# A change to a kernel

A Trainium2 kernel in raw Bass. Each change is traced through the code before it is run; then its result is given, and at the end why.

## The inputs

From the reference program:

~~~python
D_MODEL = 1024
BATCH = 1
SEQ = 1024
DEPTH = 2
N_HEADS_A = 8
HEAD_DIM = 64
WIDTH_A = N_HEADS_A * HEAD_DIM
N_IDX_HEADS = 8
IDX_DIM = 32
TOPK_MAX = 256
Q_BLOCK = 128
IDX_SCALE = (N_IDX_HEADS ** -0.5) * (IDX_DIM ** -0.5)
N_GROUPS_B = 8
GROUP_DIM_B = 64
WIDTH_B = N_GROUPS_B * GROUP_DIM_B
CHUNK = 128
IN_SPLITS = (WIDTH_A, HEAD_DIM, HEAD_DIM, N_IDX_HEADS * IDX_DIM, IDX_DIM, N_IDX_HEADS, WIDTH_B, WIDTH_B)
IN_WIDTH = WIDTH_A + 2 * HEAD_DIM + N_IDX_HEADS * IDX_DIM + IDX_DIM + N_IDX_HEADS + 2 * WIDTH_B
CONV_WIDTH = 31
D_FF = 4 * D_MODEL
ROPE_THETA = 10000.0
EPS = 1e-6
N_EVEN = (DEPTH + 1) // 2
N_ODD = DEPTH // 2
kernel_name = "hybrid_dsa_gmlp_conformer_block"
_drawn_inputs = setup_inputs
def setup_inputs(seed: int = 0) -> dict:
    key = jax.random.key(seed)
    ks = jax.random.split(key, 24)
    f32 = jnp.float32
    nrm = lambda k, shape, scale: jax.random.normal(k, shape, f32) * scale
    gain = lambda k, shape: 1.0 + 0.05 * jax.random.normal(k, shape, f32)
    x = jax.random.normal(ks[0], (BATCH, SEQ, D_MODEL), f32)
    offs = jax.random.randint(ks[1], (BATCH, 1), 0, 1024, dtype=jnp.int32)
    positions = (offs + jnp.arange(SEQ, dtype=jnp.int32)[None, :]).astype(jnp.int32)
    return {
        "x": x,
        "positions": positions,
        "ev_g_norm": gain(ks[2], (N_EVEN, D_MODEL)),
        "ev_w_in": nrm(ks[3], (N_EVEN, D_MODEL, IN_WIDTH), D_MODEL ** -0.5),
        "ev_g_q": gain(ks[4], (N_EVEN, HEAD_DIM)),
        "ev_g_k": gain(ks[5], (N_EVEN, HEAD_DIM)),
        "ev_g_kidx": gain(ks[6], (N_EVEN, IDX_DIM)),
        "ev_g_vb": gain(ks[7], (N_EVEN, WIDTH_B)),
        "ev_w_s": nrm(ks[8], (N_EVEN, N_GROUPS_B, CHUNK, CHUNK), 0.5 * CHUNK ** -0.5),
        "ev_b_s": 1.0 + nrm(ks[9], (N_EVEN, N_GROUPS_B, CHUNK), 0.05),
        "ev_w_out": nrm(ks[10], (N_EVEN, WIDTH_A + WIDTH_B, D_MODEL), (WIDTH_A + WIDTH_B) ** -0.5),
        "od_g_norm": gain(ks[11], (N_ODD, D_MODEL)),
        "od_w_pw1": nrm(ks[12], (N_ODD, D_MODEL, 2 * D_MODEL), D_MODEL ** -0.5),
        "od_w_dw": nrm(ks[13], (N_ODD, CONV_WIDTH, D_MODEL), CONV_WIDTH ** -0.5),
        "od_b_dw": nrm(ks[14], (N_ODD, D_MODEL), 0.01),
        "od_g_conv": gain(ks[15], (N_ODD, D_MODEL)),
        "od_w_pw2": nrm(ks[16], (N_ODD, D_MODEL, D_MODEL), D_MODEL ** -0.5),
        "ff_g_norm": gain(ks[17], (DEPTH, D_MODEL)),
        "ff_w1": nrm(ks[18], (DEPTH, D_MODEL, D_FF), D_MODEL ** -0.5),
        "ff_w2": nrm(ks[19], (DEPTH, D_FF, D_MODEL), 0.5 * D_FF ** -0.5),
    }
def setup_inputs(seed=0):
    import zlib
    import numpy as np
    out = dict(_drawn_inputs(seed))
    spreads = {}
    factors = {'ev_g_q': 8.0,
     'ev_g_k': 8.0,
     'ev_g_kidx': 5.064,
     'ev_g_vb': 7.143,
     'od_b_dw': 6.855,
     'ev_b_s': 4.107,
     'od_g_norm': 3.249,
     'od_g_conv': 3.043}
    for name, (base, spread) in spreads.items():
        noise = np.random.default_rng([zlib.crc32(name.encode()), seed]).standard_normal(out[name].shape)
        drawn = base * np.exp(spread * noise) if base else spread * noise
        out[name] = __import__('jax').numpy.asarray(drawn.astype(out[name].dtype))
    for name, factor in factors.items():
        out[name] = (out[name] * factor).astype(out[name].dtype)
    return out
~~~

## The kernel

This version passes the check below. Parts that the changes do not touch are left out, as marked.

~~~python
from contextlib import ExitStack
import numpy as np
import concourse.bass as bass
from concourse import mybir
ALU = mybir.AluOpType
ACT = mybir.ActivationFunctionType
F32 = mybir.dt.float32
F32R = mybir.dt.float32r
I32 = mybir.dt.int32
AX_X = mybir.AxisListType.X
P = 128
SEQ = 1024
D = 1024
KT = D // P
HALF = 512
HT = HALF // P
HEADS, HD = 8, 64
# ... lines 18 to 20 left out
GROUPS, GD = 8, 64
IDX_SCALE = (IH ** -0.5) * (ID ** -0.5)
CONV = 31
EPS = 1e-6
# ... lines 25 to 42 left out
FIRST = {}
# ... lines 44 to 62 left out
LATE = 6
# ... lines 64 to 91 left out
    first = 32 * half if half or a <= HEADS else HEADS
# ... lines 93 to 97 left out
    first = 32 * half if half or a <= HEADS + 1 else HEADS
# ... lines 99 to 105 left out
    first = sum(n for at, n in LOGIT_PLAN.items() if at < s)
# ... lines 107 to 117 left out
        for _, _, kind, t in events(s):
            if kind in ("k", "qi"):
                groups += [(kind, t, g) for g in range(1 + (kind == "qi"))]
    for half in range(2):
# ... lines 122 to 140 left out
UPS = {("ff0", 0): 0, ("ff0", 1): 32, ("ff1", 0): 64, ("ff1", 1): 64 + 8 * SOLO}
# ... lines 142 to 178 left out
CREDIT = 2
# ... lines 180 to 216 left out
def build(nc, x_t, positions, inv_freq, weights, gains, g_head, g_vb, w_s, b_s, w_dw, out_t):
    with ExitStack() as ctx:
        base = (nc.sbuf_base + 31) // 32 * 32
        def put(name, at, shape, dt=F32):
            size = int(np.prod(shape[1:])) * 4
            return nc.alloc_sbuf_tensor_at(name, shape, dt, offset=base + at), at + size
        KB = 1024
        h_buf, _ = put("h_buf", 0, [P, 2, KT, HALF], F32R)
        hid_buf, _ = put("hid_buf", 32 * KB, [P, 2, KT, HALF], F32R)
        first_p, _ = put("first_p", 32 * KB, [P, 2, KT, HALF])
        w_buf, _ = put("w_buf", 64 * KB, [P, 2, KT, HALF], F32R)
        raw, _ = put("raw", 96 * KB, [P, 2, KT, P])
        xt0, _ = put("xt0", 104 * KB, [P, KT, HALF])
        xt1, _ = put("xt1", 120 * KB, [P, KT, HALF])
# ... lines 231 to 237 left out
        pos_i, _ = put("pos_i", at_pos, [P, 8], I32)
# ... lines 239 to 241 left out
        for half in range(2):
# ... lines 243 to 249 left out
        q_tok, _ = put("q_tok", 120 * KB, [P, 8, HEADS, HD])
        x_in, _ = put("x_in", 120 * KB, [P, KT, HALF])
# ... lines 252 to 256 left out
        assert a <= 32 * KB
        k_t, a = put("k_t", 136 * KB, [P, SEQ], F32R)
# ... lines 259 to 267 left out
        early, _ = put("early", a, [P, 2, KT, P])
        qi_t6, _ = put("qi_t6", a, [P, IH, P], F32R)
        qi_t7, _ = put("qi_t7", 120 * KB, [P, IH, P], F32R)
        late_tmp, _ = put("late_tmp", 124 * KB, [P, 2, HALF])
        b_tok, a = put("b_tok", a, [P, 8, HALF])
        y_buf, c = put("y_buf", 136 * KB, [P, KT, CONV - 1 + HALF])
        c_buf, c = put("c_buf", c, [P, KT, HALF])
# ... lines 275 to 280 stand in the diff
        gain, a = put("gain", a, [P, 6, KT])
        gh, at_half = put("gh", a, [P, HD + 2 * KH])
        minus_half, end_half = put("minus_half", at_half, [P, HEADS])
        wdw, a = put("wdw", a, [P, KT, CONV])
        assert end_half <= a
# ... lines 286 to 291 stand in the diff
        qi_t1, _ = put("qi_t1", at_sums, [P, IH, P], F32R)
        qi_t = [None, None, qi_t0, qi_t1, qi_t0, qi_t1, qi_t6, qi_t7]
# ... lines 294 to 298 left out
        late_rope, _ = put("late_rope", a, [P, HALF])
        gvb, a = put("gvb", a, [P, HALF])
        end_z = a
# ... lines 302 to 313 stand in the diff
        rms_kept, _ = put("rms_kept", a, [P, HALF])
        b_f32, _ = put("b_f32", 0, [P, 2, KT, HALF])
        pair_hid, _ = put("pair_hid", 32 * KB, [P, 2, KT, HALF])
        h_second, _ = put("h_second", 136 * KB, [P, KT, HALF])
        h_first, at = put("h_first", 136 * KB + KT * (CONV - 1 + HALF) * 4, [P, KT, HALF])
        b_kept, at = put("b_kept", at, [P, 4, HALF])
        w_more, at = put("w_more", at_t_ring, [P, 2, 2, 4, P])
        w_sum, _ = put("w_sum", at, [P, 2, 2, 4, P])
        w_kept, _ = put("w_kept", at_sums, [P, 2, 2, 4, P])
        q_t1 = nc.alloc_sbuf_tensor_at("q_t1", [P, HEADS, P], F32R, offset=base + at_t_ring)
# ... lines 324 to 330 stand in the diff
            return (tap_early if n < sum(PW1_POOL) else u_ring)[:, n % 2]
        def gflat(g, k):
            return gain[:, g, bass.ds(k, 1)]
        psum = nc.alloc_psum_tensor("psum", [P, 8, HALF], F32)
        pos_f = small[:, 0:8]
        r_tok = small[:, 8:16]
        st_v, st_y, st_a = small[:, 16:20], small[:, 20:24], small[:, 24:28]
# ... lines 338 to 340 left out
        r_inv = small[:, 64:72]
# ... lines 342 to 350 left out
        def sem(name):
            return ctx.enter_context(nc.semaphore(name))
# ... lines 353 to 370 left out
        prep_sq = sem("prep_sq")
        prep_lo = sem("prep_lo")
# ... lines 373 to 379 stand in the diff
        z_sq = sem("z_sq")
        r_up = sem("r_up")
# ... lines 382 to 402 left out
        hid_lo = sem("hid_lo")
# ... lines 404 to 408 left out
        conv_sum = sem("conv_sum")
# ... lines 410 to 440 left out
        PREPS = ["z0", "z1", "ff0_0", "pw1_0", "ff0_1", "pw1_1", "ff1_0", "ff1_1"]
# ... lines 442 to 449 stand in the diff
        def name_of(stage, half):
# ... lines 451 to 455 left out
        def slot(buf, a, n):
# ... lines 457 to 463 left out
        def logits_of(a, n):
            if a < 32:
                return psum[:, logit_banks(a), 0:n]
            return psum[:, logit_banks(a):logit_banks(a) + 2, :].rearrange("p b n -> p (b n)")[:, 0:n]
# ... lines 468 to 523 left out
        def _(sp):
            def unit(w, block_index, slot):
                sp.wait_ge(lo_up, w - 1)
                sp.dma_start(raw[:, slot], weights[block_index]).then_inc(landed[slot], 16)
            def x_tile(half, k):
                if half and k == 0:
                    sp.wait_ge(prep_lo, KT)
# ... lines 531 to 603 left out
            for n, (m, block_index, late) in enumerate(W_LOADS):
# ... lines 605 to 607 left out
                elif n < W_SLOTS:
                    sp.wait_ge(hid_lo, CREDIT + HIDDEN)
# ... lines 610 to 625 left out
        def _(pe):
# ... lines 627 to 630 left out
            def sums_by_token(sums, bank=7):
                for j in range(HT):
# ... lines 633 to 641 stand in the diff
                    pe.wait_ge(tr_read, n - 2)
                    done = [at for at in CATS if at <= n - 3]
                    if done:
                        pe.wait_ge(cat_lo, len(done))
                for dst, src in parts(psum[:, 4 + n % 3, :]):
                    tr = nc.tensor.transpose(dst, src, ident[:])
                tr.then_inc(tr_up, 1)
            pe.wait_ge(consts_up, CONSTS)
            nc.tensor.matmul(psum[:, 6, 0:P], ones[:], tri[:], start=True, stop=True).then_inc(far_up, 1)
            def project(s):
# ... lines 652 to 667 left out
                for k in range(KT):
                    if c == KV and j == 0:
                        pe.wait_ge(prep_lo, half * KT + k + 1)
                    mm = products(acc, h_buf[:, 0, k, j * P:(j + 1) * P], h_buf[:, 1, k, j * P:(j + 1) * P],
                                  wb[:, 0, k, 0:n], wb[:, 1, k, 0:n], k == 0, k == KT - 1)
                    if k == KT - 1:
                        mm.then_inc(z_up, 1)
# ... lines 675 to 699 left out
            def spatial(t):
# ... lines 701 to 705 left out
                for g in range(GROUPS):
                    mm = nc.tensor.matmul(psum[:, 7, g * GD:(g + 1) * GD], ws[:, g, :], qz[:, g * GD:(g + 1) * GD],
                                          start=True, stop=True)
                mm.then_inc(spat_up, 1)
            def sums_of_x(half):
                pe.wait_ge(prep_sum, KT * (half + 1))
# ... lines 712 to 735 left out
            def scores(a):
# ... lines 737 to 754 left out
                for c0 in range(0, P * (t + 1), HALF):
# ... lines 756 to 758 left out
                    mm = nc.tensor.matmul(dst, turned_queries(t)[:, h, :], k_lo_t[:, c0:c1], start=False, stop=t >= 2)
                if t < 2:
                    if a == 0:
                        pe.wait_ge(tri_made, 1)
                    mm = nc.tensor.matmul(dst[:, t * P:(t + 1) * P], ident[:], tri_up[:], start=False, stop=True)
                mm.then_inc(qk_up, 1)
# ... lines 765 to 771 left out
            def values(a):
# ... lines 773 to 778 left out
                for b in range(t + 1):
                    mm = nc.tensor.matmul(psum[:, 7, h * HD:(h + 1) * HD], slot(pt_buf, a, P * (t + 1))[:, b * P:(b + 1) * P],
                                          v_tok[:, b, :], start=(b == 0), stop=(b == t))
                mm.then_inc(pv_up, 1)
            def attention_slot(a, half=0):
# ... lines 784 to 793 left out
                    turn_probs(turned_at(half, a))
                if summed_at(half, a) is not None:
# ... lines 796 to 801 stand in the diff
                for k in range(4, KT):
                    products(psum[:, slot, :], w_buf[:, 0, k, cols], w_buf[:, 1, k, cols],
                             hid_buf[:, 0, k, :], hid_buf[:, 1, k, :], k == 4, False)
            def attention(half):
# ... lines 806 to 810 left out
                        pe.wait_ge(qk_masked, end)
                        gated_half(first, 0)
# ... lines 813 to 819 stand in the diff
                for k in range(KT):
                    if ready is not None:
                        pe.wait_ge(ready, ready_at + k + 1)
                    cols = slice(slot * P, (slot + 1) * P)
                    mm = products(psum[:, slot, :], w_buf[:, 0, k, cols], w_buf[:, 1, k, cols],
                                  operand[:, 0, k, :], operand[:, 1, k, :], k == 0, k == KT - 1)
                    if k == KT - 1:
# ... lines 827 to 832 stand in the diff
                    mm = products(psum[:, slot, :], w_buf[:, 0, k, cols], w_buf[:, 1, k, cols],
                                  hid_buf[:, 0, k, :], hid_buf[:, 1, k, :], False, k == 3)
                    if k == 3:
# ... lines 836 to 844 stand in the diff
                if count > 4:
# ... lines 846 to 874 stand in the diff
                    down = first + 16 * q + 8
                    if q == 3 and (stage, half) == ("ff0", 0):
                        units(down, 4, hidden, hid_lo, CREDIT + ups + 8 * q, ((1, lambda: queries(4)),))
                        for r in range(4):
                            unit(down + 4 + r, r, hidden)
# ... lines 880 to 891 stand in the diff
                    attention(0)
                if (name, half) == ("wout", 1):
                    attention(1)
                if name == "wout":
                    pe.wait_ge(cat_lo, 8 * (half + 1))
                    for m in range(8):
                        logits = () if half else late_logits(m)
                        if m < 3:
                            attended_half(first + m, m, logits)
                        else:
                            unit(first + m, m % 4, hid_buf, logits=logits)
                elif name in ("ff0", "ff1"):
                    mlp(name, half, *OPERAND[name, half])
# ... lines 905 to 911 stand in the diff
            for g in range(PAIRED_STEPS):
                v, term, p = g // 4, term_of(g), g % 4
# ... lines 914 to 920 left out
                for j in range(4):
# ... lines 922 to 928 left out
                    mm = nc.tensor.matmul(acc, lo, h_buf[:, 0, k, :], start=False, stop=j == 3, skip_group_check=True)
                mm.then_inc(product_up, 1)
        @block.gpsimd
        def _(pool):
            pool.sem_inc(hid_lo, CREDIT)
            pool.sem_inc(y_up, CREDIT)
            pool.sem_inc(act_lo, CREDIT)
            nc.gpsimd.memset(ident[:], 0.0).then_inc(pool_chain, 1)
            nc.gpsimd.memset(tri[:], 0.0).then_inc(pool_chain, 1)
            nc.gpsimd.memset(ones[:], 1.0).then_inc(consts_up, 1)
# ... lines 939 to 945 left out
            def split_lo(w, src, dst_hi, dst_lo, done=lo_up):
                pool.wait_ge(hi_up, w + 1)
                nc.gpsimd.tensor_tensor(dst_lo, src, dst_hi.bitcast(F32), ALU.subtract).then_inc(done, 1)
            chain = [3]
            def link(ins):
                chain[0] += 1
                ins.then_inc(pool_chain, 1)
                pool.wait_ge(pool_chain, chain[0])
# ... lines 954 to 969 left out
            def index_queries(s, t):
# ... lines 971 to 979 left out
                T(qi_stack[:, :, 1, :], q, qi_stack[:, :, 0, :].bitcast(F32), ALU.subtract).then_inc(qi_done, 1)
# ... lines 981 to 990 left out
            def rms_x(half):
                pool.wait_ge(x_var, half + 1)
                T(r_tok[:, 4 * half:4 * half + 4], st_v, minus_half[:, 0:HT], ALU.pow).then_inc(stat_diag, 1)
# ... lines 994 to 1049 left out
            def units(first, count, job=None, last=False, taps=None, taps_from=0):
                def group(i):
                    for r in range(4):
                        if not (last and isinstance(i, int) and i == count // 4 - 1 and r >= 4 - AHEAD):
                            split_main(first + 4 * i + r + AHEAD, (r + AHEAD) % 4)
                        if job:
                            job(i, r)
                        if taps:
                            add_taps(taps_from + sum(taps[:4 * i + r]), taps[4 * i + r])
                if taps:
                    for i in range(count // 4):
                        group(i)
                    return
                with pool.Fori(0, count // 4 - last) as i:
                    group(i)
                if last:
                    group(count // 4 - 1)
            def mlp(stage, half, hidden):
                first, ups = FIRST[stage, half], UPS[stage, half]
# ... lines 1069 to 1128 left out
        def _(act):
            chain = [0]
            def link(ins):
                chain[0] += 1
                ins.then_inc(act_chain, 1)
                act.wait_ge(act_chain, chain[0])
# ... lines 1135 to 1344 left out
            def units(first, count, job=None, last=False, unrolled=False, taps=None, taps_from=0):
                def group(i):
                    for r in range(4):
                        if not (last and isinstance(i, int) and i == count // 4 - 1 and r >= 4 - AHEAD):
                            split_main(first + 4 * i + r + AHEAD, (r + AHEAD) % 4,
                                       15 + first // 2 + 2 * i + (r + AHEAD) // 2)
                        if job:
                            job(i, r)
                        if taps:
                            scale_taps(taps_from + sum(taps[:4 * i + r]), taps[4 * i + r])
                if first == 0 or taps or unrolled:
                    for i in range(count // 4):
                        group(i)
                    return
                with act.Fori(0, count // 4 - last) as i:
                    group(i)
                if last:
                    group(count // 4 - 1)
# ... lines 1363 to 1410 left out
            def mlp(stage, half, hidden, following):
                first, ups = FIRST[stage, half], UPS[stage, half]
                for q in chunks_of(stage):
# ... lines 1414 to 1435 left out
                    if q == chunks_of(stage)[-1]:
                        if (stage, half) == ("ff0", 0):
                            queries(4)
                        down = first + 16 * q + 8
# ... lines 1440 to 1446 left out
            for name, half, _, count in STAGES:
# ... lines 1448 to 1470 left out
                elif name == "pw1":
# ... lines 1472 to 1478 left out
                    if half:
                        act.wait_ge(hid_lo, CREDIT + 64)
                        act.wait_ge(conv_sum, CREDIT + 8)
# ... lines 1482 to 1488 left out
                else:
                    if (name, half) == ("ff0", 1):
                        act.wait_ge(y_up, CREDIT + 9)
                    if (name, half) == ("ff1", 0):
                        act.wait_ge(y_up, CREDIT + 18)
# ... lines 1494 to 1556 left out
        def _(dve):
            V = nc.vector
            chain = [0]
            def link(ins):
# ... lines 1561 to 1591 stand in the diff
                                       in1=flat(dst, 0, k).bitcast(F32), op0=ALU.mult, op1=ALU.subtract
                                       ).then_inc(prep_lo, 1)
            def add_squares(n, ring):
                dve.wait_ge(prep_sq, n + 1)
                if not isinstance(n, int) or n >= 1:
                    dve.wait_ge(prep_sum, n)
                V.tensor_tensor(sq_sum[:], sq_sum[:], sq_ring[:, ring], ALU.add).then_inc(prep_sum, 1)
            def add_x_squares(half, k):
                n = half * KT + k
                dve.wait_ge(prep_sq, n + 1)
                if n:
                    dve.wait_ge(prep_sum, n)
                acc, square = psum[:, 7, :], (tmp if half else sq_ring)[:, k % 2]
                if k == 0:
                    ins = V.tensor_copy(acc, square)
                else:
                    ins = V.tensor_tensor(sq_sum[:] if k == KT - 1 else acc, acc, square, ALU.add)
                ins.then_inc(prep_sum, 1)
            def prep(n0, k, ring, src, dst, g):
                prep_low(n0 + k, k, src, dst, g)
                add_squares(n0 + k, ring)
            def rms_x(half):
                dve.wait_ge(stat_up, STAT[f"z{half}"] + 1)
                if half:
                    dve.wait_ge(stat_diag, 1)
# ... lines 1617 to 1622 stand in the diff
            dve.wait_ge(hi_up, 2)
            V.tensor_tensor(wb[:, 1, :, cols], src, wb[:, 0, :, cols].bitcast(F32), ALU.subtract).then_inc(second_lo, 1)
# ... lines 1625 to 1637 left out
            C2 = float(np.float32(np.round((TWO_PI - C1) * 2 ** 19) / 2 ** 19))
            C3 = float(np.float32(TWO_PI - C1 - C2))
# ... lines 1640 to 1646 left out
            for a in range(2):
                ins = V.scalar_tensor_tensor(out=rope_tables[:, a], in0=turns[:, a], scalar=-C1, in1=ang,
# ... lines 1649 to 1656 left out
            def process_keys(s, t, n):
# ... lines 1658 to 1662 left out
                for m, at in enumerate((slice(0, HD // 2), slice(HD // 2, KH))):
                    ins = V.scalar_tensor_tensor(out=x[:, :, at], in0=x[:, :, at], scalar=r_k[:, t % 2, m:m + 1],
# ... lines 1665 to 1678 left out
                for stack, src, _ in stacks:
                    ins = V.tensor_copy(stack[:, 0:2], src[:, None].broadcast_to([P, 2, 2, src.shape[2]]))
                link(ins)
                for stack, src, end in stacks:
                    d = src.shape[2]
                    ins = V.tensor_tensor(stack[:, 2:end], src[:, None].broadcast_to([P, end - 2, 2, d]),
                                          stack[:, 0:end - 2].bitcast(F32), ALU.subtract)
                ins.then_inc(z_proc, 1)
# ... lines 1687 to 1698 left out
            def gate_v(t):
# ... lines 1700 to 1702 left out
                V.tensor_tensor(b_tok[:, t, :], b_tok[:, t, :], psum[:, 7, :], ALU.mult).then_inc(spat_used, 1)
            def index_scores(n):
# ... lines 1705 to 1707 left out
                sums = psum[:, 6:8, :].rearrange("p b n -> p (b n)") if t >= LATE else scores
                dst, src, w = (scores if h == IH - 1 else sums)[:, c0:c1], relu_of(n)[:, 0:c1 - c0], w_idx[t % 4][:, h:h + 1]
                if h == 0:
                    ins = V.tensor_scalar(dst, src, w, None, ALU.mult)
                else:
                    dve.wait_ge(logit_used, n if t < 4 else n - 1)
                    ins = V.scalar_tensor_tensor(out=dst, in0=src, scalar=w, in1=sums[:, c0:c1], op0=ALU.mult, op1=ALU.add)
# ... lines 1715 to 1769 left out
            def attention_slot(a, half=0):
# ... lines 1771 to 1775 left out
                logits, m = logits_of(a, n), bias_of(a)
# ... lines 1777 to 1855 left out
            def units(first, count, *jobs):
                def group(i):
                    for r in range(4):
                        for job in jobs:
                            if job:
                                job(i, r)
                with dve.Fori(0, count // 4) as i:
                    group(i)
            def add_residual(first, half):
                def job(i, r):
# ... lines 1866 to 1872 left out
                    V.tensor_tensor(x, x, psum[:, r, :], ALU.add).then_inc(unit_read, 1)
# ... lines 1874 to 1879 left out
            def convolve(half, first_step, end_step):
                for n in range(first_step, end_step):
# ... lines 1882 to 1885 left out
                    if half and k == 0:
                        dve.wait_ge(y_up, CREDIT + 9 + 2 + ct)
                    if k == 0:
                        ins = V.tensor_scalar(acc, yflat(ct, 0), wdw[:, ct, 0:1], gain[:, B_DW, ct:ct + 1],
                                              ALU.mult, ALU.add)
                    else:
                        ins = V.scalar_tensor_tensor(out=c_buf[:, ct, :] if k == CONV - 1 else acc, in0=yflat(ct, k),
                                                     scalar=wdw[:, ct, k:k + 1], in1=acc, op0=ALU.mult, op1=ALU.add)
                    ins.then_inc(conv_step, 1)
            def first_tap(ct):
                dve.wait_ge(y_up, CREDIT + 9 + 2 + ct)
                dve.wait_ge(act_in, ct + 1)
                V.tensor_scalar(c_buf[:, ct, :], yflat(ct, 0), wdw[:, ct, 0:1], gain[:, B_DW, ct:ct + 1],
                                ALU.mult, ALU.add).then_inc(conv_first, 1)
            def conv_squares(half):
                def job(i, r):
                    done = sum(SQUARED_AT[half][:4 * i + r])
                    for at in range(done, done + SQUARED_AT[half][4 * i + r]):
                        n = 8 * half + at
                        dve.wait_ge(conv_sq, n + 1)
                        dve.wait_ge(conv_sum, CREDIT + n)
                        V.tensor_tensor(c_sum[:], c_sum[:], v_ring[:, at % 2], ALU.add).then_inc(conv_sum, 1)
                def any_job(i, r):
                    n = 4 * i + r
                    dve.wait_ge(conv_sq, n + 1)
                    dve.wait_ge(conv_sum, CREDIT + n)
                    V.tensor_tensor(c_sum[:], c_sum[:], v_ring[:, r % 2], ALU.add).then_inc(conv_sum, 1)
                return job if half else any_job
            def swish_arg(half):
                def job(i, r):
                    k = 4 * i + r
                    n = 8 * half + k
                    dve.wait_ge(act_silu, CREDIT + n - 1)
                    V.scalar_tensor_tensor(out=u_ring[:, r % 2], in0=flat(c_buf, None, k), scalar=gflat(G_CONV, k),
                                           in1=conv_bc[:], op0=ALU.mult, op1=ALU.mult).then_inc(act_in, 1)
# ... lines 1921 to 1926 left out
            def low_weights(m):
                dve.wait_ge(w_hi, m + 1)
                V.tensor_tensor(w_pair(m, 1), w_source(m), w_pair(m, 0).bitcast(F32), ALU.subtract).then_inc(w_lo, 1)
            def sum_weights(m):
# ... lines 1931 to 1940 left out
                if term in (S1, S3):
                    ins = V.tensor_tensor(dst, tiles[0], tiles[1], ALU.add if term == S1 else ALU.subtract)
                elif term == S2:
                    ins = V.tensor_tensor(dst, dst, tiles[0], ALU.subtract)
                else:
                    ins = V.tensor_tensor(dst, tiles[0], dst, ALU.subtract)
                ins.then_inc(w_summed, 1)
            def normalise_inputs():
                dve.wait_ge(h_second_up, KT)
                for k in range(KT):
                    V.tensor_tensor(h_second[:, k, :], h_second[:, k, :], rms_bc[:], ALU.mult).then_inc(h_second_up, 1)
                dve.wait_ge(h_first_in, 16)
                for k in range(KT):
                    V.scalar_tensor_tensor(out=h_first[:, k, :], in0=h_first[:, k, :], scalar=gflat(G_FF1, k),
                                           in1=rms_kept[:], op0=ALU.mult, op1=ALU.mult).then_inc(h_first_up, 1)
            def mlp(stage, half, following):
                first, ups = FIRST[stage, half], UPS[stage, half]
# ... lines 1958 to 1965 stand in the diff
                    dve.wait_ge(y_up, CREDIT + 9)
                if conv:
                    dve.wait_ge(consts_in, CONSTS_IN + 16)
                    dve.wait_ge(y_up, CREDIT + 9 * (conv_half + 1))
                for q in chunks_of(stage):
                    up, down = first + 16 * q, first + 16 * q + 8
                    def relu_scaled(i, r):
                        k = 4 * i + r
                        n = ups + 8 * q + k
                        dve.wait_ge(unit_up, up + k + 1)
                        dve.wait_ge(squared, CREDIT + n - 1)
                        V.scalar_tensor_tensor(out=t_ring[:, r % 2], in0=psum[:, r, :], scalar=0.0, in1=rms_bc[:],
# ... lines 1978 to 1984 left out
                    if late and q == 0:
                        for r in range(16):
                            if r < 8:
                                relu_scaled(r // 4, r % 4)
                            else:
                                add_residual(down, half)((r - 8) // 4, r % 4)
# ... lines 1991 to 1993 left out
                    if conv and not late and q < 3:
                        for r in range(16):
# ... lines 1996 to 1998 left out
                            else:
                                add_residual(down, half)((r - 8) // 4, r % 4)
# ... lines 2001 to 2007 stand in the diff
                        squares = conv_squares(1)
                        for r in range(8):
                            relu_scaled(r // 4, r % 4)
                            done = FF1_FROM + sum(FF1_TAPS[:16 + r])
# ... lines 2012 to 2018 stand in the diff
                    if (stage, half) == ("ff1", 1) and q == 0:
# ... lines 2020 to 2027 stand in the diff
                            split_queries(4)
                            residual, rounds = add_residual(down, half), more_topk(1)
                            units(down, 4, residual, rounds)
# ... lines 2031 to 2038 left out
                        if (stage, half) == ("ff1", 1):
                            residual = add_residual(down, half)
                            units(down, 4, residual)
# ... lines 2042 to 2053 left out
            for name, half, _, count in STAGES:
# ... lines 2055 to 2073 left out
                elif name == "wout":
                    dve.wait_ge(x_full, 32)
                    clear_sum()
                    units(first, 8, add_residual(first, half), final(0, "pw1_0", G_OD, h_buf))
                elif name == "pw2":
                    clear_sum()
                    prepare = final(half, f"ff1_{half}", G_FF1, OPERAND[name, half][1])
                    if half:
                        units(first, 8, add_residual(first, half), prepare)
                        continue
                    residual = add_residual(first, half)
                    for m in range(8):
                        done = PW2_FROM + sum(PW2_TAPS[:m])
                        residual(m // 4, m % 4)
                        convolve(1, done, done + PW2_TAPS[m] // 2)
# ... lines 2089 to 2096 stand in the diff
                            dve.wait_ge(unit_up, first + 8 * part + 4 * i + r + 1)
                            dve.wait_ge(y_up, CREDIT + p + half)
                            V.tensor_tensor((t_ring, s_ring)[r % 2][:, r // 2], psum[:, r, :], rms_bc[:], ALU.mult
                                            ).then_inc(unit_read, 1)
                        return job
                    if half:
                        dve.wait_ge(hid_lo, CREDIT + 64)
# ... lines 2104 to 2112 left out
                    else:
                        units(first, 8, scale_pair(0))
# ... lines 2115 to 2118 left out
            def sum_activations(v, z):
# ... lines 2120 to 2138 left out
                V.tensor_tensor(dst, left, right, ALU.subtract).then_inc(b_sum, 1)
            def read_hidden(g):
# ... lines 2141 to 2143 left out
                V.tensor_tensor(x, product_bank(g), x, ALU.add).then_inc(product_read, 1)
            def read_output(g):
# ... lines 2146 to 2149 left out
                V.tensor_tensor(x, x, product_bank(g), ALU.add).then_inc(product_read, 1)
# ... lines 2151 to 2168 left out
def kernel(**inputs):
# ... lines 2170 to 2181 left out
    def mlp_blocks(layer):
        up = units_of(np.asarray(inputs["ff_w1"])[layer])[0].reshape(4, 8, P, KT, P)
        down = units_of(np.asarray(inputs["ff_w2"])[layer])
# ... lines 2185 to 2196 left out
    arrays = {
# ... lines 2198 to 2204 left out
        "w_s": np.asarray(inputs["ev_w_s"])[0].transpose(2, 0, 1),
        "b_s": np.asarray(inputs["ev_b_s"])[0].T,
        "w_dw": np.asarray(inputs["od_w_dw"])[0].reshape(CONV, KT, P).transpose(2, 1, 0),
    }
    arrays = {name: np.ascontiguousarray(a) for name, a in arrays.items()}
    nc = bacc.Bacc("TRN2", target_bir_lowering=False, num_devices=1)
    args = [nc.dram_tensor(name, a.shape, mybir.dt.from_np(a.dtype), kind="ExternalInput").ap()
            for name, a in arrays.items()]
    out_t = nc.dram_tensor("out_t", (KT, P, SEQ), F32, kind="ExternalOutput").ap()
    build(nc, *args, out_t)
    r = run_bass_kernel_spmd(nc, [arrays], core_ids=[0])
    return np.ascontiguousarray(r.results[0]["out_t"].reshape(D, SEQ).T)[None]
~~~

## The check

Each version is built for the chip and then run in the instruction-level simulator with its race detector on. The run must end, and the outputs must be finite and agree with the reference within bounds. A version can fail by a data race, a semaphore race, a deadlock, NaN or inf, wrong values, a read of memory that it has not written, or a refusal by the build. The simulator fills memory that was never written with NaN and refuses most reads of bytes that still belong to an earlier tile. The race detector takes semaphore waits and drains, with what follows from them, as order. Queue order serves between TensorE's matmuls and transposes, except in the row-tile case below; on another engine it does not order a compute instruction's write after an earlier compute instruction's read, whatever the distance. It also counts as data races, when nothing orders them, two engines on one PSUM bank and 32-partition quadrant, reads included; two matmuls from different row tiles of one tiling mode into one bank and quadrant; and two Pool instructions in which different Q7 cores both read or both write the same 16 partitions, the cores being counted from each operand's start partition. A wait on an engine's compute instruction covers its earlier compute instructions. Most reads of SBUF or PSUM bytes last written under another tensor's name are refused, padding included.

## Change 1, to the kernel above

~~~diff
--- before.py
+++ after.py
@@ -275,6 +275,8 @@
         u_ring, c = put("u_ring", c, [P, 2, HALF])
         v_ring, c = put("v_ring", c, [P, 2, HALF])
         assert c <= a
+        mean_r, c = put("mean_r", c, [P, P], F32R)
+        assert c <= a
         ident, a = put("ident", a, [P, P])
         ones, a = put("ones", a, [P, P])
         tri, a = put("tri", a, [P, P])
@@ -286,6 +288,7 @@
         small, a = put("small", a, [P, 176])
         at_sums = a
         sq_ring, a = put("sq_ring", a, [P, 2, HALF])
+        sq_lo, _ = put("sq_lo", a, [P, HALF], F32R)
         sq_sum, a = put("sq_sum", a, [P, HALF])
         again = a
         qi_t0, a = put("qi_t0", again, [P, IH, P], F32R)
@@ -302,12 +305,14 @@
         a_tok0, _ = put("a_tok0", again, [P, HALF])
         rms_bc, a = put("rms_bc", again, [P, HALF])
         tri_up, _ = put("tri_up", a, [P, P])
-        diag_buf, a = put("diag_buf", a, [P, HALF])
+        root, _ = put("root", a, [P, HALF])
+        sum_hi, a = put("sum_hi", a, [P, HALF], F32R)
         at_t_ring = a
         t_ring, a = put("t_ring", a, [P, 2, HALF])
         mask2, _ = put("mask2", a, [P, 3 * P])
         s_ring, a = put("s_ring", a, [P, 2, HALF])
         conv_bc, a = put("conv_bc", a, [P, HALF])
+        c_lo, _ = put("c_lo", a, [P, HALF], F32R)
         c_sum, a = put("c_sum", a, [P, HALF])
         tap_early, _ = put("tap_early", a, [P, 2, HALF])
         a_tok, a = put("a_tok", a, [P, HALF])
@@ -324,7 +329,6 @@
         q_t = [q_t0, q_t1]
         assert max(a + 2 * KB, end_z) + base <= nc.sbuf_usable_end, (a, end_z)
         x_kept = nc.dram_tensor("x_kept", (P, KT, HALF), F32)
-        diag = diag_buf[:]
         def yflat(k, at):
             return y_buf[:, k, bass.ds(at, HALF)]
         def scaled_tap(n):
@@ -373,7 +377,8 @@
         prep_sum = sem("prep_sum")
         stat_up = sem("stat_up")
         stat_diag = sem("stat_diag")
-        stat_bc = sem("stat_bc")
+        stat_split = sem("stat_split")
+        mean_up = sem("mean_up")
         z_up = sem("z_up")
         z_read = sem("z_read")
         z_proc = sem("z_proc")
@@ -442,8 +447,8 @@
         PREP = {name: n for n, name in enumerate(PREPS)}
         STATS = ["z0", "z1", "ff0_0", "pw1_0", "ff0_1", "conv0", "pw1_1", "ff1_0", "conv1", "ff1_1"]
         STAT = {name: n for n, name in enumerate(STATS)}
-        BCS = [s for s in STATS if s[0] != "z"]
-        BC = {name: n for n, name in enumerate(BCS)}
+        MEANS = [s for s in STATS if s[0] != "z"]
+        MEAN = {name: n for n, name in enumerate(MEANS)}
         OPERAND = {("ff0", 0): (h_buf, hid_buf), ("pw1", 0): (h_buf, None), ("ff0", 1): (hid_buf, h_buf),
                    ("pw1", 1): (hid_buf, None), ("pw2", 0): (h_buf, hid_buf), ("ff1", 0): (hid_buf, h_buf),
                    ("pw2", 1): (hid_buf, h_buf), ("ff1", 1): (h_buf, hid_buf)}
@@ -633,9 +638,11 @@
                     mm = nc.tensor.matmul(psum[:, bank, j:j + 1], sums[:, j * P:(j + 1) * P], ones[:, 0:1],
                                           start=True, stop=True)
                 mm.then_inc(stat_up, 1)
-            def broadcast_rms():
-                mm = nc.tensor.matmul(psum[:, 7, :], ones[:], diag, start=True, stop=True)
-                mm.then_inc(stat_bc, 1)
+            def mean_of(name, sum_lo):
+                pe.wait_ge(stat_split, MEAN[name] + 1)
+                nc.tensor.matmul(psum[:, 7, :], mean_r[:], sum_hi[:], start=True, stop=False)
+                mm = nc.tensor.matmul(psum[:, 7, :], mean_r[:], sum_lo[:], start=False, stop=True)
+                mm.then_inc(stat_up, 1)
             def transpose_group(key, parts):
                 n = TR[key]
                 if n >= 3:
@@ -796,6 +803,7 @@
                     values(summed_at(half, a))
             for s in range(NSTEP):
                 project(s)
+            pe.wait_ge(mean_up, 1)
             def gated_half(m, slot):
                 pe.wait_ge(lo_up, 32 + m + 1)
                 cols = slice(slot * P, (slot + 1) * P)
@@ -813,7 +821,7 @@
                 gated_half(first + 1, 1)
                 cat(4 * half + 3, 1)
                 gated_half(first + 2, 2)
-            def unit(m, slot, operand, ready=None, ready_at=0, logits=()):
+            def unit(m, slot, operand, ready=None, ready_at=0, logits=(), mean=None):
                 pe.wait_ge(lo_up, 32 + m + 1)
                 if not isinstance(m, int) or m >= 4:
                     pe.wait_ge(unit_read, m - 3)
@@ -827,6 +835,8 @@
                         mm.then_inc(unit_up, 1)
                     if k % 2 and logits:
                         index_logits(logits[k // 2])
+                    if k == 1 and mean:
+                        mean_of(*mean)
             def attended_half(m, slot, logits=()):
                 cols = slice(slot * P, (slot + 1) * P)
                 for k in range(4):
@@ -836,9 +846,9 @@
                         mm.then_inc(unit_up, 1)
                     if logits:
                         index_logits(logits[k])
-            def units(first, count, operand, ready=None, ready_at=0, after=()):
+            def units(first, count, operand, ready=None, ready_at=0, after=(), mean=None):
                 for r in range(4):
-                    unit(first + r, r, operand, ready if r == 0 else None, ready_at)
+                    unit(first + r, r, operand, ready if r == 0 else None, ready_at, mean=mean if r == 1 else None)
                     for at, job in after:
                         if at == r:
                             job()
@@ -846,29 +856,13 @@
                     with pe.Fori(1, count // 4) as i:
                         for r in range(4):
                             unit(first + 4 * i + r, r, operand)
-            def rms_jobs(name, prep):
-                def take():
-                    pe.wait_ge(prep_sum, KT * (PREP[prep] + 1))
-                    sums_by_token(sq_sum)
-                def spread():
-                    pe.wait_ge(stat_diag, STAT[name] + 1)
-                    broadcast_rms()
-                return ((0, take), (1, spread))
-            def conv_rms_jobs(half):
-                def take():
-                    pe.wait_ge(conv_sum, CREDIT + 8 * (half + 1))
-                    sums_by_token(c_sum)
-                def spread():
-                    pe.wait_ge(stat_diag, STAT[f"conv{half}"] + 1)
-                    broadcast_rms()
-                return ((0, take), (1, spread))
             def mlp(stage, half, operand, hidden):
                 first = FIRST[stage, half]
                 name = name_of(stage, half)
                 ups = UPS[stage, half]
                 for q in chunks_of(stage):
                     if q == 0:
-                        units(first, 8, operand, prep_lo, KT * PREP[name], rms_jobs(name, name))
+                        units(first, 8, operand, prep_lo, KT * PREP[name], mean=(name, sq_lo))
                     else:
                         units(first + 16 * q, 8, operand)
                     late = q == SOLO - 1 and (stage, half) == ("ff1", 0)
@@ -880,12 +874,12 @@
                             if r == 2:
                                 scores(32)
                         continue
-                    after = ()
+                    mean = None
                     if late:
-                        after = conv_rms_jobs(1)
+                        mean = ("conv1", c_lo)
                     elif q == 3 and (stage, half) == ("ff0", 1):
-                        after = conv_rms_jobs(0)
-                    units(down, 8, hidden, hid_lo, CREDIT + ups + 8 * q, after)
+                        mean = ("conv0", c_lo)
+                    units(down, 8, hidden, hid_lo, CREDIT + ups + 8 * q, mean=mean)
             for name, half, _, count in STAGES:
                 first = FIRST[name, half]
                 if (name, half) == ("wout", 0):
@@ -905,7 +899,7 @@
                 elif name == "pw1":
                     n = name_of(name, half)
                     operand = OPERAND[name, half][0]
-                    units(first, 8, operand, prep_lo, KT * PREP[n], rms_jobs(n, n))
+                    units(first, 8, operand, prep_lo, KT * PREP[n], mean=(n, sq_lo))
                     units(first + 8, 8, operand)
                 else:
                     units(first, 8, OPERAND[name, half][0], act_lo, CREDIT + 8 * half)
@@ -1561,31 +1555,29 @@
                 chain[0] += 1
                 ins.then_inc(dve_chain, 1)
                 dve.wait_ge(dve_chain, chain[0])
-            def rsqrt(dst, v, n):
-                y, a = st_y[:, 0:n], st_a[:, 0:n]
+            def rms_of(name, sums, sum_lo, dst):
+                if name in PREP:
+                    dve.wait_ge(prep_sum, KT * (PREP[name] + 1))
+                else:
+                    dve.wait_ge(conv_sum, CREDIT + KT * (1 + (name == "conv1")))
+                link(V.tensor_copy(sum_hi[:], sums[:]))
+                V.tensor_tensor(sum_lo[:], sums[:], sum_hi[:].bitcast(F32), ALU.subtract
+                                ).then_inc(stat_split, 1)
+                dve.wait_ge(stat_up, STAT[name] + 1)
+                v, y, a, b = psum[:, 7, :], root[:], dst[:], sums[:]
                 link(V.tensor_scalar(y.bitcast(I32), v.bitcast(I32), 1, None, ALU.logical_shift_right))
-                link(V.tensor_scalar(y.bitcast(I32), y.bitcast(I32), -1.0, float(0x5F3759DF), ALU.mult, ALU.add))
-                for step in range(3):
-                    link(V.tensor_tensor(a, y, y, ALU.mult))
-                    link(V.scalar_tensor_tensor(out=a, in0=a, scalar=-0.5, in1=v, op0=ALU.mult, op1=ALU.mult))
-                    link(V.scalar_tensor_tensor(out=dst if step == 2 else y, in0=a, scalar=1.5, in1=y,
-                                                op0=ALU.add, op1=ALU.mult))
-            def rms_of(name, dst):
-                dve.wait_ge(stat_up, STAT[name] + 1)
-                link(V.tensor_scalar(st_v[:, 0:HT], psum[:, 7, 0:HT], 1.0 / D, EPS, ALU.mult, ALU.add))
-                rsqrt(dst, st_v[:, 0:HT], HT)
-            def rms_diag(name):
-                rms_of(name, r_inv[:, 0:HT])
-                for j in range(HT):
-                    ins = V.tensor_scalar(diag[:, j * P:(j + 1) * P], ident[:], r_inv[:, j:j + 1], None, ALU.mult)
-                    if j < HT - 1:
-                        link(ins)
-                ins.then_inc(stat_diag, 1)
-            def rms_spread(name, dst):
-                dve.wait_ge(stat_bc, BC[name] + 1)
-                link(V.tensor_copy(dst[:], psum[:, 7, :]))
+                link(V.tensor_scalar(y.bitcast(I32), y.bitcast(I32), -1.0, float(0x5F1FFFF9), ALU.mult, ALU.add))
+                link(V.tensor_tensor(a, y, y, ALU.mult))
+                link(V.scalar_tensor_tensor(out=a, in0=a, scalar=-0.703952253, in1=v, op0=ALU.mult, op1=ALU.mult))
+                link(V.scalar_tensor_tensor(out=y, in0=a, scalar=0.703952253 * 2.38924456, in1=y,
+                                            op0=ALU.add, op1=ALU.mult))
+                link(V.tensor_tensor(a, y, y, ALU.mult))
+                link(V.tensor_tensor(a, a, v, ALU.mult))
+                link(V.tensor_scalar(b, a, 0.375, -1.25, ALU.mult, ALU.add))
+                link(V.tensor_tensor(b, b, a, ALU.mult))
+                link(V.scalar_tensor_tensor(out=a, in0=b, scalar=1.875, in1=y, op0=ALU.add, op1=ALU.mult))
             def clear_sum():
-                link(V.memset(sq_sum[:], 0.0))
+                link(V.memset(sq_sum[:], EPS * D / P))
             def prep_low(n, k, src, dst, g):
                 dve.wait_ge(prep_hi, n + 1)
                 V.scalar_tensor_tensor(out=flat(dst, 1, k), in0=src, scalar=gflat(g, k),
@@ -1617,6 +1609,7 @@
                 V.tensor_scalar(st_v, psum[:, 2 if half else 7, 0:HT], 1.0 / D, EPS, ALU.mult, ALU.add).then_inc(x_var, 1)
             dve.sem_inc(conv_sum, CREDIT)
             dve.wait_ge(far_up, 1)
+            V.tensor_scalar(mean_r[:], ones[:], 1.0 / D, None, ALU.mult).then_inc(mean_up, 1)
             link(V.scalar_tensor_tensor(out=far[:], in0=tri[:], scalar=1 / NEG, in1=psum[:, 6, 0:P],
                                         op0=ALU.mult, op1=ALU.mult))
             wb, cols, src = z_block(1)
@@ -1958,8 +1951,7 @@
                 name = name_of(stage, half)
                 conv = CONV_IN.get((stage, half))
                 conv_half = int(half == 0)
-                rms_diag(name)
-                rms_spread(name, rms_bc)
+                rms_of(name, sq_sum, sq_lo, rms_bc)
                 if (stage, half) == ("ff1", 0):
                     link(V.tensor_copy(rms_kept[:], rms_bc[:]))
                 if (stage, half) == ("ff0", 1):
@@ -2001,7 +1993,7 @@
                             convolve(0, CONV * KT * done // CONV_UNITS, CONV * KT * (done + 1) // CONV_UNITS)
                         continue
                     if late:
-                        link(V.memset(c_sum[:], 0.0))
+                        link(V.memset(c_sum[:], EPS * D / P))
                     if q >= 2 and (stage, half) == ("ff0", 0):
                         topk((5, 6), STEPS_01 + 4 * (q - 2 + 16 * q))
                     if late:
@@ -2012,7 +2004,7 @@
                             convolve(1, done, done + FF1_TAPS[16 + r])
                             squares(r // 4, r % 4)
                     elif conv and q == 3:
-                        link(V.memset(c_sum[:], 0.0))
+                        link(V.memset(c_sum[:], EPS * D / P))
                         units(up, 8, relu_scaled, conv_squares(0))
                     else:
                         units(up, 8, relu_scaled, more_topk(0))
@@ -2020,8 +2012,7 @@
                         normalise_inputs()
                     if q == chunks_of(stage)[-1]:
                         if conv:
-                            rms_diag(conv)
-                            rms_spread(conv, conv_bc)
+                            rms_of(conv, c_sum, c_lo, conv_bc)
                         if following:
                             clear_sum()
                         if (stage, half) == ("ff0", 0):
@@ -2089,8 +2080,7 @@
                         prepare(m // 4, m % 4)
                         convolve(1, done + PW2_TAPS[m] // 2, done + PW2_TAPS[m])
                 elif name == "pw1":
-                    rms_diag(f"pw1_{half}")
-                    rms_spread(f"pw1_{half}", rms_bc)
+                    rms_of(f"pw1_{half}", sq_sum, sq_lo, rms_bc)
                     def scale_pair(part):
                         def job(i, r):
                             p = 8 * half + 4 * part + 2 * i + r // 2
~~~

### Trace

1. Hunks, in order.
- Allocation: `mean_r` [P,P] F32R is added after `v_ring` in the `c` chain, with a second `assert c <= a`.
- `sq_lo` (F32R) sits on the address of `sq_sum`, and `c_lo` on that of `c_sum`. `root` and `sum_hi` share the old `diag_buf` bytes. `diag` goes.
- Semaphores: `stat_bc` goes; `stat_split` and `mean_up` come. `BC` becomes `MEAN`.
- PE: `broadcast_rms` becomes `mean_of`, two matmuls into bank 7. `pe.wait_ge(mean_up, 1)` follows the projections. `unit` and `units` take `mean`, fired in unit r=1 after k=1. `rms_jobs` and `conv_rms_jobs` go, with their `prep_sum`, `conv_sum` and `stat_diag` waits.
- DVE: `rms_of` is rewritten over [P,HALF]. The clears become `EPS * D / P`. `mean_r` is written just after `far_up`. The callers in mlp, conv and pw1 follow.

2. Arithmetic. Is the new root right? The sum starts at EPS·1024/128 on each partition. The matmul with 1/1024 over 128 partitions adds EPS·8·128/1024 = EPS, so v = mean + EPS. The seed is 0x5F1FFFF9 − (i>>1), computed in fp32 with an error of some tens of ulps. Next, a = −0.70395·y²·v and y = (a + 1.68191)·y, which is 0.70395·(2.38924 − v·y²)·y. With a = v·y², the last step is (1.875 − 1.25a + 0.375a²)·y, which is 1 at a = 1 with zero first and second derivatives. Both clears of `c_sum` and `clear_sum` carry the EPS seed; the x sums keep their own EPS in `rms_x`. The values are sound.

3. In-place `sq_lo` over `sq_sum`. `V.tensor_tensor(sum_lo[:], sums[:], sum_hi...)` reads each element under its own name and writes the same address. PE reads `sq_lo`, last written as `sq_lo`. Later `V.tensor_scalar(b, a, 0.375, ...)` writes `sq_sum` and only afterwards is it read as `sq_sum`. That write comes after `dve.wait_ge(stat_up, STAT[name] + 1)`, so the PE read is over. `c_lo` on `c_sum` goes the same way.

4. `root` over `sum_hi`. The first write of `root` follows the same `stat_up` wait, which covers the matmul reading `sum_hi`. The DVE's own read of `sum_hi` is ordered through `stat_split`, PE and `stat_up`. At the next call the `sum_hi` copy follows linked reads of `root`. `tri_up` lies there too, but its PE readers (t < 2) precede the wout units whose residuals feed the `prep_sum` wait.

5. Counts and deadlock. MEANS runs ff0_0, pw1_0, ff0_1, conv0, pw1_1, ff1_0, conv1, ff1_1. For ff0_0, `prep_sum` must reach 8·3 = 24. `stat_split` must reach 1 on PE, and `stat_up` 3 on DVE after the two x sums. A middle case, conv0: `conv_sum` CREDIT + 8, `stat_split` 4, `stat_up` 6. The last, ff1_1: 8·8 = 64, `stat_split` 8, `stat_up` 10. Is PE able to reach unit r=1 while DVE waits? Unit down+1 needs `unit_read` of down−2; DVE has read every up unit before calling `rms_of(conv, ...)`. For q = 0 the previous stage's units are all read. No cycle shows in the printed lines.

6. Bank 7. DVE reads `v` in the shift, the −0.70395 product and `V.tensor_tensor(a, a, v)`, all linked. PE's next `mean_of` waits for the next `stat_split`. Each instruction has one PSUM input. The operands are legal: F32R written by DVE, then two F32R matmuls of 128×512, one bank.

7. Now `mean_r`. Who else owns its bytes between its write and its reads? Offsets are counted from 136 KB. `y_buf` is 8·542·4 = 17344, `c_buf` 16384 to 33728, `u_ring` 4096 to 37824, `v_ring` 4096 to 41920. So `mean_r` is 41920 to 42432. `h_first` ends at 33728 and `b_kept` at 41920, so both stop short of it. `w_sum` does not follow `b_kept`, because `w_more, at = put("w_more", at_t_ring, ...)` moves `at` first.

8. The `a` chain covers the same range. It goes `k_t` at 136 KB, the omitted lines, then `b_tok, a = put("b_tok", a, [P, 8, HALF])`, 16384 bytes ending at the `a` of the assert. The assert demands a ≥ 42432. `mean_r` can miss `b_tok` only if b_tok begins at 42432 or later, so a ≥ 58816. How large can `a` be? What follows it:
- `ident`, `ones`, `tri` 1536; `gain` 192; `gh` about 1024; `wdw` 992; `small` 704: 4448.
- `sq_ring` and `sq_sum`: 6144.
- `rms_bc`, `sum_hi`, `t_ring`, `s_ring`, `conv_bc`, `c_sum`, `a_tok`: 18432.
- The 2 KB of the final assert.

That makes 31072. With 208 KB usable, a ≤ 212992 − 139264 − 31072 = 42656, less base. Even all 224 KB would give at most 59040, and the Trainium skill puts the usable part near 208 KB. So `mean_r` lies inside `b_tok`; with a between 42432 and 42656 it lies in row t = 7. The space left above 42432 is about 224 bytes. The omitted allocations do not let the exact `a` be formed, so the new assert may also fail, but that is not shown.

9. Times. `V.tensor_scalar(mean_r[:], ones[:], 1.0 / D, ...)` is issued directly after `dve.wait_ge(far_up, 1)`, before any z block is projected. `b_tok` is the projection's token-major half of branch B: `gate_v(t)` does `V.tensor_tensor(b_tok[:, t, :], b_tok[:, t, :], psum[:, 7, :], ALU.mult)` for t = 0, the middle and 7. For t = 7 this writes the bytes of `mean_r` on all partitions. `mean_r` has no second writer; `mean_up` reaches 1 once.

10. The first reader: `nc.tensor.matmul(psum[:, 7, :], mean_r[:], sum_hi[:], ...)` in ff0_0, after the projections and wout. `pe.wait_ge(mean_up, 1)` after `project` guards only against an unfinished first write and does nothing for the later overwrite. The bytes were last written as `b_tok`, so the read under the name `mean_r` is refused.

11. Neighbours. The `mean_r` write has no link, but later linked DVE instructions and the waits built on them precede the `b_tok` write of the last tiles, so a race there looks unlikely. `rms_bc` as scratch `a` is written after `stat_up`; its earlier DVE readers in the previous stage fed units PE has already passed.

12. Weighing. The arithmetic, counts and scratch aliases hold. The overlap of `mean_r` with `b_tok` holds on every schedule and is met at the first mean in ff0_0. A failing space assert is the lesser possibility. The forecast is a refused read of another tensor's bytes.

Verdict before the run: it reads memory that it has not written, or goes out of bounds (chance of passing: 7 in 100).

### Result

The version read memory that it had not written, or went out of bounds.

~~~text
RuntimeError: Attempt to read data for sbuf tensor mean_r_99 (id: 56) accessed memory that's potentially conflicting with
  - b_tok_94 (line 222, 
~~~

## Trying a fix

Steps 8 to 10 found this: `mean_r`, the tensor read, lies in `b_tok`, the conflicting one, at 41920 to 42432. With at most 224 bytes spare, its 512 cannot be appended; a copy built in each call's dead `dst` bytes needs no space or long life.

~~~diff
--- before.py
+++ after.py
@@ -276,6 +276,4 @@
         v_ring, c = put("v_ring", c, [P, 2, HALF])
         assert c <= a
-        mean_r, c = put("mean_r", c, [P, P], F32R)
-        assert c <= a
         ident, a = put("ident", a, [P, P])
         ones, a = put("ones", a, [P, P])
@@ -304,4 +302,5 @@
         end_z = a
         a_tok0, _ = put("a_tok0", again, [P, HALF])
+        mean_rms, _ = put("mean_rms", again, [P, P], F32R)
         rms_bc, a = put("rms_bc", again, [P, HALF])
         tri_up, _ = put("tri_up", a, [P, P])
@@ -312,4 +311,5 @@
         mask2, _ = put("mask2", a, [P, 3 * P])
         s_ring, a = put("s_ring", a, [P, 2, HALF])
+        mean_conv, _ = put("mean_conv", a, [P, P], F32R)
         conv_bc, a = put("conv_bc", a, [P, HALF])
         c_lo, _ = put("c_lo", a, [P, HALF], F32R)
@@ -379,5 +379,4 @@
         stat_diag = sem("stat_diag")
         stat_split = sem("stat_split")
-        mean_up = sem("mean_up")
         z_up = sem("z_up")
         z_read = sem("z_read")
@@ -641,6 +640,7 @@
             def mean_of(name, sum_lo):
                 pe.wait_ge(stat_split, MEAN[name] + 1)
-                nc.tensor.matmul(psum[:, 7, :], mean_r[:], sum_hi[:], start=True, stop=False)
-                mm = nc.tensor.matmul(psum[:, 7, :], mean_r[:], sum_lo[:], start=False, stop=True)
+                mean = mean_rms if name in PREP else mean_conv
+                nc.tensor.matmul(psum[:, 7, :], mean[:], sum_hi[:], start=True, stop=False)
+                mm = nc.tensor.matmul(psum[:, 7, :], mean[:], sum_lo[:], start=False, stop=True)
                 mm.then_inc(stat_up, 1)
             def transpose_group(key, parts):
@@ -804,5 +804,4 @@
             for s in range(NSTEP):
                 project(s)
-            pe.wait_ge(mean_up, 1)
             def gated_half(m, slot):
                 pe.wait_ge(lo_up, 32 + m + 1)
@@ -1562,4 +1561,6 @@
                     dve.wait_ge(conv_sum, CREDIT + KT * (1 + (name == "conv1")))
                 link(V.tensor_copy(sum_hi[:], sums[:]))
+                mean = mean_rms if name in PREP else mean_conv
+                link(V.tensor_scalar(mean[:], ones[:], 1.0 / D, None, ALU.mult))
                 V.tensor_tensor(sum_lo[:], sums[:], sum_hi[:].bitcast(F32), ALU.subtract
                                 ).then_inc(stat_split, 1)
@@ -1610,5 +1611,4 @@
             dve.sem_inc(conv_sum, CREDIT)
             dve.wait_ge(far_up, 1)
-            V.tensor_scalar(mean_r[:], ones[:], 1.0 / D, None, ALU.mult).then_inc(mean_up, 1)
             link(V.scalar_tensor_tensor(out=far[:], in0=tri[:], scalar=1 / NEG, in1=psum[:, 6, 0:P],
                                         op0=ALU.mult, op1=ALU.mult))
~~~

Each mean matrix is written after a link that covers earlier DVE reads of `dst`, is published by `stat_split`, and is overwritten only after `stat_up`. No chain grows, and no count but the linked DVE chain changes. The risk is an unprinted reader or tenant of `rms_bc` or `conv_bc`, an overwrite of `ones` in left-out lines, or a fault further on that the refusal hid; the first use of `dst` moves only slightly earlier. Chance of passing: 80 in 100.

The patched version passed the check.

The run confirms the bytes under `dst` as a home for the matrix; the patched version was not run on a chip. The patch cures the fault and gives up the constant built once. The one new `link`, around the write of `mean`, adds more order than needed, since `stat_split` covers that write. "at most 224 bytes spare" rests on a wrong sum: the printed lines bound the spare only by 1248 less base, so "cannot be appended" is unproven. "no count but the linked DVE chain changes" omits the dropped `mean_up`.

## Why change 1 failed

The rule that decides is the check's: most reads of bytes last written under another tensor's name are refused, the read of `mean_r` among them. The new `assert c <= a` proves only where the tensor ends. The buffers put before it in the `c` chain begin life after `b_tok` is finished, but the constant is written first and must outlive it.

Before the change the PE spread the root with `ones`, which has bytes of its own past `b_tok`, so no long-lived constant lay in the overlaid range. That ff0_0's mean is the failing read is likely.

A chip would be harmed: the stationary operand would hold branch data instead of 1/1024, so every mean would be wrong (not run).

The trace in hindsight. The forecast before the first run was right. Steps 7 to 10 decided it.

Step 2 is false in "which is 1 at a = 1 with zero first and second derivatives": the polynomial's slope there is −1.25 + 0.75 = −0.5 and its second derivative 0.75. It is √a times the polynomial that is flat.

Step 8 is false in its first sum. `gh` does not advance `a`: `wdw` is put at the same `a`, and `assert end_half <= a` keeps `gh` and `minus_half` within the 992 bytes of `wdw`. The sum is 1536 + 192 + 992 + 704 = 3424, not 4448, and the total 30048, so 208 KB allows `a` up to 43680 less base, up to 1248 bytes above 42432 and not 224. That is still far below 58816, so `mean_r` lies inside `b_tok` as the step concluded. The build settles its other doubt, which rested on left-out allocations: the assert held. The patched version drops it together with `mean_r`.

To carry over. When a change puts a long-lived constant into a region that overlays an earlier buffer, compare its write and last read with that buffer's writes and reads; an assert on the end offset proves only size.
